# A change to a kernel

A Trainium2 kernel in raw Bass. Each change is traced through the code before it is run; then its result is given, and at the end why.

## The inputs

From the reference program:

~~~python
D_MODEL = 1024
BATCH = 1
SEQ = 256
DEPTH = 2
GRID_W = 64
CTX_LEN = 256
N_MIXERS = 2
N_CONV_LAYERS = (DEPTH + 1) // 2
N_ATTN_LAYERS = DEPTH // 2
CONV_CH = D_MODEL
CONV_WIDTH = 31
CONV_PAD = CONV_WIDTH // 2
HEAD_DIM = 64
N_HEADS = D_MODEL // HEAD_DIM
N_KV_HEADS = N_HEADS // 4
GROUP = N_HEADS // N_KV_HEADS
Q_DIM = N_HEADS * HEAD_DIM
KV_DIM = N_KV_HEADS * HEAD_DIM
WINDOW = 128
BLOCK = 128
ROPE_THETA = 10000.0
ROPE_PAIRS = HEAD_DIM // 4
N_EXPERTS = 16
N_GROUPS = 4
EXPERTS_PER_GROUP = N_EXPERTS // N_GROUPS
TOP_K = 2
D_EXPERT = D_MODEL // 2
EPS = 1e-6
NEG_INF = -1e30
kernel_name = "hybrid_conv_swa_moe_diffusion_block"
_drawn_inputs = setup_inputs
def setup_inputs(seed: int = 0) -> dict:
    key = jax.random.key(seed)
    ks = jax.random.split(key, 25)
    def nrm(k, shape, scale):
        return jax.random.normal(k, shape, jnp.float32) * scale
    d, f = D_MODEL, D_EXPERT
    return {
        "x": nrm(ks[0], (BATCH, SEQ, d), 1.0),
        "c": nrm(ks[1], (BATCH, d), 1.0),
        "ctx": nrm(ks[2], (BATCH, CTX_LEN, d), 1.0),
        "c_ctx": nrm(ks[3], (d,), 1.0),
        "w_mod": nrm(ks[4], (DEPTH, d, 6 * d), 0.5 * d ** -0.5),
        "b_mod": nrm(ks[5], (DEPTH, 6 * d), 0.02),
        "norm1_g": 1.0 + nrm(ks[6], (DEPTH, d), 0.02),
        "norm2_g": 1.0 + nrm(ks[7], (DEPTH, d), 0.02),
        "conv_w_pw1": nrm(ks[8], (N_CONV_LAYERS, d, 2 * CONV_CH), d ** -0.5),
        "conv_b_pw1": nrm(ks[9], (N_CONV_LAYERS, 2 * CONV_CH), 0.02),
        "conv_w_dw": nrm(ks[10], (N_CONV_LAYERS, CONV_WIDTH, CONV_CH), CONV_WIDTH ** -0.5),
        "conv_b_dw": nrm(ks[11], (N_CONV_LAYERS, CONV_CH), 0.02),
        "conv_ln_g": 1.0 + nrm(ks[12], (N_CONV_LAYERS, CONV_CH), 0.02),
        "conv_ln_b": nrm(ks[13], (N_CONV_LAYERS, CONV_CH), 0.02),
        "conv_w_pw2": nrm(ks[14], (N_CONV_LAYERS, CONV_CH, d), CONV_CH ** -0.5),
        "conv_b_pw2": nrm(ks[15], (N_CONV_LAYERS, d), 0.02),
        "attn_w_qkv": nrm(ks[16], (N_ATTN_LAYERS, d, Q_DIM + 2 * KV_DIM), d ** -0.5),
        "attn_w_o": nrm(ks[17], (N_ATTN_LAYERS, Q_DIM, d), Q_DIM ** -0.5),
        "attn_sink": nrm(ks[18], (N_ATTN_LAYERS, N_HEADS), 1.0),
        "router_w": nrm(ks[19], (d, N_EXPERTS), d ** -0.5),
        "router_b": nrm(ks[20], (N_EXPERTS,), 0.01),
        "moe_w_gate": nrm(ks[21], (DEPTH, N_EXPERTS, d, f), d ** -0.5),
        "moe_w_up": nrm(ks[22], (DEPTH, N_EXPERTS, d, f), d ** -0.5),
        "moe_w_down": nrm(ks[23], (DEPTH, N_EXPERTS, f, d), f ** -0.5),
        "final_g": 1.0 + nrm(ks[24], (d,), 0.02),
    }
def setup_inputs(seed=0):
    import zlib
    import numpy as np
    out = dict(_drawn_inputs(seed))
    spreads = {}
    factors = {'norm1_g': 5.793,
     'conv_b_pw1': 4.241,
     'conv_b_dw': 3.925,
     'conv_ln_g': 5.039,
     'conv_ln_b': 6.082,
     'conv_b_pw2': 2.725,
     'attn_sink': 8.0,
     'final_g': 2.852}
    for name, (base, spread) in spreads.items():
        noise = np.random.default_rng([zlib.crc32(name.encode()), seed]).standard_normal(out[name].shape)
        drawn = base * np.exp(spread * noise) if base else spread * noise
        out[name] = jnp.asarray(drawn.astype(out[name].dtype))
    for name, factor in factors.items():
        out[name] = (out[name] * factor).astype(out[name].dtype)
    return out
~~~

## The kernel

This version passes the check below. Parts that the changes do not touch are left out, as marked.

~~~python
import numpy as np
import concourse.bass as bass
from concourse import mybir
from contextlib import ExitStack
FP32 = mybir.dt.float32
I32 = mybir.dt.int32
ALU = mybir.AluOpType
ACT = mybir.ActivationFunctionType
AX = mybir.AxisListType
P = 128
D = 1024
KD = D // P
SEQ, CTX = 256, 256
NT = (SEQ + CTX) // P
NX = SEQ // P
HALF = 512
TAPS, PAD = 31, 15
DVE_TAPS = 27
HD, NH, NKV, GROUP = 64, 16, 4, 4
WINDOW = 128
GRID_W, ROPE_PAIRS, THETA = 64, 16, 10000.0
NE, NG, EPG = 16, 4, 4
# ... lines 23 to 25 left out
TILE = 64
NTOK = (NT * P, NX * P)
MAXJ = tuple(n // TILE for n in NTOK)
ROWS = (NE + (2 * NTOK[0] - NE) // TILE) * TILE + TILE
ROOM = ROWS + MAXJ[0] * TILE
MOD_THIRD = 2048
DMA_CREDIT = 16
CREDIT = 1
SLOTS, SLOTW = 3, 3 * D * F // P
RING = ((0, 1, 2), (1, 0, 2))
# ... lines 36 to 38 left out
def shape_constants():
    i = np.arange(P)
    ident = np.eye(P)
    before = (i[:, None] < i[None, :]) * 1.0
    ones = np.ones((P, P))
# ... lines 44 to 48 left out
    ang = np.stack([(tok // GRID_W).astype(np.float32)[:, None] * inv,
                    (tok % GRID_W).astype(np.float32)[:, None] * inv], axis=1)
    cos, sin = np.cos(ang), np.sin(ang)
    rope = np.concatenate([np.stack([cos, cos], 2).reshape(SEQ, HD),
                           np.stack([-sin, sin], 2).reshape(SEQ, HD)], axis=1)
# ... lines 54 to 60 stand in the diff
        self.eng, self.sem, self.base, self.n = eng, sem, base, 0
    def step(self, ins):
        self.n += 1
        ins.then_inc(self.sem, 1)
        self.eng.wait_ge(self.sem, self.base + self.n)
def backbone(nc, x, c, ctx_in, c_ctx, w_mod, b_mod, norm1_g, norm2_g, w_pw1, b_pw1, w_dw, b_dw, ln_g, ln_b,
# ... lines 67 to 69 left out
    xs_d = nc.dram_tensor("xs_d", [ROOM, D], FP32, kind="Internal").ap()
    x_src = [x[0, t * P:(t + 1) * P, :] for t in range(NX)] + [ctx_in[0, t * P:(t + 1) * P, :] for t in range(NX)]
    es = ExitStack()
    with es:
        def sb(name, shape, dt=FP32):
            return es.enter_context(nc.sbuf_tensor(name, shape, dt))
        def sem(name):
            return es.enter_context(nc.semaphore(name))
        W = sb("W", [P, SLOTS * SLOTW])
        R = W[:, 0:24576]
        V = W[:, 24576:32768]
        P1 = W[:, 32768:36864]
# ... lines 82 to 92 stand in the diff
        sg = sb("sg", [P, HALF])
        odd_sum = sb("odd_sum", [P, HALF])
        last_sum = sb("last_sum", [P, HALF])
        par = sb("par", [P, 9 * KD])
        b1_c = par[:, 0:2 * KD].rearrange("p (h m) -> p h m", h=2)
        bdw_c, lng_c, lnb_c = (par[:, (2 + i) * KD:(3 + i) * KD] for i in range(3))
# ... lines 99 to 105 stand in the diff
        spare = sb("spare", [P, 16])
        mod1 = sb("mod1", [P, 2, 2, 2, KD])
        A1 = sb("A1", [P, 2, 2, KD])
        zrow = sb("zrow", [P, HALF])
        ssq = sb("ssq", [P, NT])
        rstd = sb("rstd", [P, NT])
# ... lines 112 to 120 left out
        wt = sb("wt", [P, 2, NT])
        wsum = sb("wsum", [P, NT])
        slot_f = sb("slot_f", [P, 2, NT])
        slot = sb("slot", [P, 2, NT], I32)
# ... lines 125 to 129 left out
        bank = [es.enter_context(nc.psum_tensor(f"bank{i}", [P, HALF], FP32)) for i in range(8)]
        pw1 = R[:, 0:16384].rearrange("p (j h c m) -> p j h c m", j=KD, h=2, m=KD)
        pw2 = R[:, 16384:24576].rearrange("p (m n) -> p m n", m=KD)
        mod0_w = [R[:, 16384 + MOD_THIRD * k:16384 + MOD_THIRD * (k + 1)] for k in range(4)] + \
                 [V[:, MOD_THIRD * k:MOD_THIRD * (k + 1)] for k in range(4)]
        modk_w = [V[:, MOD_THIRD * q:MOD_THIRD * (q + 1)] for q in range(4)] + [E[:, :]]
# ... lines 136 to 142 stand in the diff
        A2b = [Vb[:, 2, :], Vb[:, 3, :]]
        B2b = [Vb[:, 4, :], Vb[:, 5, :]]
        G2b = [Vb[:, 6, :], Vb[:, 7, :]]
# ... lines 146 to 151 stand in the diff
        X = [P2[:, HALF * i:HALF * (i + 1)] for i in range(3)] + [E[:, 3 * HALF:4 * HALF]]
        XT = [P2[:, HALF * (3 + i):HALF * (4 + i)].rearrange("p (j h s) -> p j h s", j=4, h=2) for i in range(3)]
# ... lines 154 to 165 stand in the diff
        qT = E[:, :].rearrange("p (j t) -> p j t", j=KD)
        Sm = [R[:, 8192 + HALF * i:8192 + HALF * (i + 1)] for i in range(2)]
        Pm = [R[:, 9216 + HALF * i:9216 + HALF * (i + 1)] for i in range(2)]
        PT = [R[:, 10240 + HALF * i:10240 + HALF * (i + 1)] for i in range(2)]
# ... lines 170 to 176 left out
        small_in, par_in, first_in = sem("small_in"), sem("par_in"), sem("first_in")
        modb_zero, modb_in = sem("modb_zero"), sem("modb_in")
        mod0_in = [sem(f"mod0_in{i}") for i in range(4)]
        pw1_in, pw2_in = sem("pw1_in"), sem("pw2_in")
# ... lines 181 to 183 left out
        mod_row = sem("mod_row")
        mod_cols, mods_out = sem("mod_cols"), sem("mods_out")
        mod1_in, A1_ready = sem("mod1_in"), sem("A1_ready")
        vec_in, A2_ready = sem("vec_in"), sem("A2_ready")
        ssq_done, sqrt_done, xn_ready = sem("ssq_done"), sem("sqrt_done"), sem("xn_ready")
        xT_ps, hT_act, hT_dve = sem("xT_ps"), sem("hT_act"), sem("hT_dve")
        vpad_zero, last_ready, pool_order = sem("vpad_zero"), sem("last_ready"), sem("pool_order")
        g_ps, a_ps, sg_ready, v_ready, conv_done = sem("g_ps"), sem("a_ps"), sem("sg_ready"), sem("v_ready"), sem("conv_done")
        pw1_used, sum_ps, mean_ready = sem("pw1_used"), sem("sum_ps"), sem("mean_ready")
        dif_ready, sq_ready, sq_used, var_ps = sem("dif_ready"), sem("sq_ready"), sem("sq_used"), sem("var_ps")
        std_ready, z_ready, y_ready = sem("std_ready"), sem("z_ready"), sem("y_ready")
# ... lines 195 to 200 stand in the diff
        L = range(2)
        S2 = range(2)
# ... lines 203 to 211 left out
        further_x = sems("further_x")
        ov = {k: sem(f"further_{k}") for k in ("xt_ps", "xt", "gu", "silu", "h", "ht_ps", "ht", "y_ps", "y", "out")}
# ... lines 214 to 224 stand in the diff
        vec1_in, fin_in = sem("vec1_in"), sem("fin_in")
        out_ready, out_done = sem("out_ready"), sem("out_done")
# ... lines 227 to 235 left out
        def _(sp):
            for i in range(4):
                if i == 1:
                    for t in FIRST_ORDER:
                        sp.dma_start(xr[:, t, :], x_src[t]).then_inc(x_in[t], 16)
                for k in (2 * i, 2 * i + 1):
                    sp.dma_start(mod0_w[k], w_mod[0].rearrange("(p k) n -> p k n", k=KD)[:, k, 0:MOD_THIRD]).then_inc(mod0_in[i], 16)
            sp.dma_start(R[:, 0:16384], w_pw1[0].rearrange("(p j) n -> p (j n)", j=KD)).then_inc(pw1_in, 16)
            sp.wait_ge(mod_done, 1)
            with sp.Fori(0, KD) as k:
                w_k = [w_mod[l].rearrange("(p k) n -> k p n", k=KD) for l in L]
                sp.wait_ge(mod_used, k * 3 + CREDIT)
                sp.dma_start(V[:, 0:4096], w_k[0][bass.ds(k, 1), :, MOD_THIRD:3 * MOD_THIRD].rearrange("k p n -> (k p) n")).then_inc(modk_in[0], 16)
# ... lines 249 to 257 stand in the diff
                def load(w, e, dst, signal):
                    sp.dma_start(dst.rearrange("p (h n) -> p h n", h=2), w[bass.ds(e, 1)].rearrange("e p h n -> (e p) h n")).then_inc(signal, 16)
                def gate(e, slot):
                    load(wg_v[l], e, ring[slot][:, 0:4096], gu_in[slot])
                def up(e, slot):
                    load(wu_v[l], e, ring[slot][:, 4096:8192], gu_in[slot])
                def down(e, slot):
                    load(wd_v[l], e, ring[slot][:, 8192:12288], d_in[slot])
                at = RING[l]
                if l == 0:
                    sp.wait_ge(pw1_used, 1)
                else:
                    sp.wait_ge(proj_ps, 8)
                gate(0, at[0])
# ... lines 272 to 277 stand in the diff
                    sp.wait_ge(mix_ps, NT + NX)
                    gate(1, at[1])
                up(1, at[1])
                down(1, at[1])
                sp.wait_ge(h2_ready, NT if l == 0 else NT + NX)
                gate(2, at[2])
                up(2, at[2])
                sp.wait_ge(routed, l + 1)
                sp.wait_ge(x_tile[1], 32 * (PAIRS + 1) * l + 32)
                down(2, at[2])
                def refill(e, r):
                    before = e - SLOTS
                    s, slot = r % 2, at[r % SLOTS]
                    count(before, l)
# ... lines 292 to 302 stand in the diff
                        refill(SLOTS + 6 * e6 + r, r)
                refill(NE - 1, 0)
            moe_weights(0)
# ... lines 306 to 317 stand in the diff
            for t in range(NX):
                sp.wait_ge(out_ready, t + 1)
                sp.dma_start(out[0, t * P:(t + 1) * P, :], xr[:, t, :]).then_inc(out_done, 16)
            sp.wait_ge(out_done, 16 * NX)
        @block.gpsimd
        def _(pool):
            further = pool.alloc_register("further_pool")
            pool.reg_mov(further, 0)
# ... lines 326 to 331 stand in the diff
                nc.gpsimd.memset(cum[i][:, :], 0.0).then_inc(vpad_zero, 1)
            credits = [signal for signal in (v_ready, *h_ready, *ht_ready, *y_ready_m, ov["gu"], ov["y_ps"], ov["y"], mod_used)]
            for i, signal in enumerate(credits):
                nc.gpsimd.memset(spare[0:1, i:i + 1], 0.0).then_inc(signal, CREDIT)
            def bias_rows(slot0, third):
                for g in range(4):
                    src = b_mod[third // 3:third // 3 + 1, (third % 3) * MOD_THIRD + g * HALF:(third % 3) * MOD_THIRD + (g + 1) * HALF]
                    pool.dma_start(modb[32 * g:32 * g + 2, slot0, :], src.broadcast_to([2, HALF])).then_inc(modb_in, 16)
            for i, signal in enumerate((*y_out, ov["out"])):
                pool.dma_start(spare[0:1, 12 + i:13 + i], small_c[0:1, 0:1]).then_inc(signal, DMA_CREDIT)
# ... lines 342 to 348 stand in the diff
            until = pool.alloc_register("until")
            def wait_count(signal, count):
                pool.reg_mov(until, count)
                pool.wait_ge(routed, 1)
                pool.wait_ge(signal, until)
# ... lines 354 to 383 stand in the diff
            pool.wait_ge(mods_out, 64)
            shift_scale(1)
            vecs = [(G1b, 1, 0), (B2b, 1, D), (A2b, 2, 0)]
            for dst, third, off in vecs:
                for r in range(2):
                    pool.dma_start(dst[r], row(mod_d[third, r, off:off + D], P)).then_inc(vec_in, 16)
            pool.dma_start(n2b, row(norm2_g[0], P)).then_inc(vec_in, 16)
            pool.dma_start(b2b, row(b_pw2[0], P)).then_inc(vec_in, 16)
            nc.gpsimd.memset(zrow[:, :], 0.0).then_inc(xs_zero_src, 1)
            pool.wait_ge(xs_zero_src, 1)
            pool.dma_start(xs_d[0:ROWS, :].rearrange("(p a) (b n) -> p (a b) n", p=P, n=HALF),
                           zrow[:, :].unsqueeze(1).to_broadcast([P, ROWS // P * 2, HALF])).then_inc(xs_zero, 16)
            def moe_rows(l):
                nt = NTOK[l] // P
# ... lines 398 to 424 left out
                with pool.Fori(0, PAIRS) as i:
                    for s in S2:
# ... lines 427 to 441 left out
                        with pool.If(n > 0):
                            with pool.Fori(1, MAXJ[l]) as j:
                                with pool.If(j < n + 1):
                                    q = pool.snap(further)
                                    with pool.If(j < n):
                                        wait_count(ov["xt_ps"], q + 1)
                                        load_rows(X[2 + s], pool.snap(at + j * TILE + TILE), further_x[s])
                                    wait_count(ov["y"], q + 1 + CREDIT)
                                    store_rows(Y[2], pool.snap(at + j * TILE), ov["out"])
                                    pool.reg_add(further, further, 1)
                        further_rows(e + 2, s)
                for s in S2:
# ... lines 454 to 470 stand in the diff
            further = act.alloc_register("further_act")
            act.reg_mov(further, 0)
            order = Order(act, act_order)
# ... lines 474 to 479 left out
            act.dma_start(small[:, :], small_c).then_inc(small_in, 16)
# ... lines 481 to 512 left out
            for m in range(KD):
                act.wait_ge(z_ready, m + 1)
                nc.scalar.activation(u[:, m, :], u[:, m, :], ACT.Silu, bias=lnb_c[:, m:m + 1], scale=lng_c[:, m:m + 1]).then_inc(y_ready, 1)
            def second_norm(l, ts, base):
                for n, t in enumerate(ts):
                    act.wait_ge(mix_read, base + n + 1)
                    nc.scalar.activation(h2[:, t, :], xr[:, t, :], ACT.Square, accum_out=ssq[:, t:t + 1]).then_inc(ssq2_done, 1)
                    act.wait_ge(ssq2_done, base + n + 1)
                    nc.scalar.activation(rstd[:, t:t + 1], ssq[:, t:t + 1], ACT.Sqrt, bias=eps_t[:, 0:1], scale=1.0 / D).then_inc(sqrt2_done, 1)
                for n, t in enumerate(ts):
                    act.wait_ge(h2T_ps, base + n + 1)
                    for half in range(2):
                        last = nc.scalar.activation(h2T[l][:, 4 * half:4 * half + 4, t * P:(t + 1) * P],
# ... lines 526 to 531 stand in the diff
                act.wait_ge(routed, l + 1)
                with act.Fori(0, NE // 2) as i:
# ... lines 534 to 536 left out
                    for s in S2:
# ... lines 538 to 540 left out
                        nc.scalar.activation(Y[s], bank[2 + s][:, :], ACT.Copy).then_inc(y_ready_m[s], 1)
                        with act.If(n > 0):
                            with act.Fori(1, MAXJ[l]) as j:
                                with act.If(j < n + 1):
                                    q = act.snap(further)
                                    act.wait_ge(ov["gu"], q + 1 + CREDIT)
                                    nc.scalar.activation(H[s], bank[s][:, 0:256], ACT.Silu).then_inc(ov["silu"], 1)
                                    act.wait_ge(ov["y_ps"], q + 1 + CREDIT)
# ... lines 549 to 566 stand in the diff
                modulated(1, hT1, t, NT + t + 1)
            for n, (t, b) in enumerate(KV_BANKS):
                act.wait_ge(proj_ps, n + 1)
# ... lines 570 to 576 stand in the diff
            def probs(n):
                b, h = n // NH, n % NH
# ... lines 579 to 581 left out
                nc.scalar.activation(Pm[n % 2], Sm[n % 2], ACT.Exp, bias=stat[:, b, 1, h:h + 1],
                                     accum_out=stat[:, b, 0, h:h + 1]).then_inc(p_ready, 1)
            def probs_T(n):
# ... lines 585 to 587 left out
                nc.scalar.activation(PT[n % 2], bank[4 + 2 * (n % 2)][:, :], ACT.Copy).then_inc(pT_ready, 1)
# ... lines 589 to 595 left out
            for t in range(NX):
                for h in range(2):
                    act.wait_ge(oT_ps, 2 * t + h + 1)
# ... lines 599 to 610 stand in the diff
        def _(pe):
            further = pe.alloc_register("further_pe")
            pe.reg_mov(further, 0)
# ... lines 614 to 620 left out
            def rows_T(t, rows, signal):
                v = rows.rearrange("p (c j) -> p j c", j=KD)
                for j in range(KD):
                    last = nc.tensor.transpose(bank[2 * t + j // 4][:, (j % 4) * P:(j % 4 + 1) * P], v[:, j, :], ident)
                last.then_inc(signal, 1)
# ... lines 626 to 653 left out
            for m in range(KD):
# ... lines 655 to 669 left out
                if m:
                    pe.wait_ge(conv_done, m)
                    last = nc.tensor.matmul(bank[7][:, :], ones, u[:, m - 1, :], start=(m == 1), stop=False)
                if m == KD - 1:
                    last.then_inc(pw1_used, 1)
            pe.wait_ge(conv_done, KD)
            nc.tensor.matmul(bank[7][:, :], ones, u[:, KD - 1, :], start=False, stop=True).then_inc(sum_ps, 1)
            for m in range(KD):
# ... lines 678 to 687 stand in the diff
            def router(l, ts, base):
                for n, t in enumerate(ts):
# ... lines 690 to 699 stand in the diff
                for t in range(nt + 1):
                    own = [(ones, i) for i in range(min(t, nt))] + ([(before, t)] if t < nt else [])
# ... lines 702 to 711 left out
            def down(s, slot, signal):
# ... lines 713 to 722 left out
            def moe(l):
# ... lines 724 to 727 left out
                def experts(i, k, sixes):
                    slot = [RING[l][(2 * k + s) % SLOTS] for s in S2]
# ... lines 730 to 735 left out
                    for s in S2:
# ... lines 737 to 748 left out
                        with pe.If(n > 0):
                            with pe.Fori(1, MAXJ[l]) as j:
                                with pe.If(j < n + 1):
# ... lines 752 to 759 left out
                                    pe.wait_ge(ov["ht"], q + 1)
                                    pe.wait_ge(y_ready_m[s], PAIRS * l + i + 1 + CREDIT)
                                    pe.wait_ge(ov["y"], q + CREDIT)
# ... lines 763 to 768 left out
                for i in (6, 7):
                    experts(i, i % 3, 2)
# ... lines 771 to 785 stand in the diff
            for t, b, n0 in [(t, b, 2) for t, b in KV_BANKS] + [(t, b, h) for t, h, b in Q_BANKS]:
                for j in range(KD):
                    last = nc.tensor.matmul(bank[b][:, :], hT1[:, j, t * P:(t + 1) * P], wqkv[:, j, n0 * HALF:(n0 + 1) * HALF],
                                            start=(j == 0), stop=(j == KD - 1))
                last.then_inc(proj_ps, 1)
            for n, (t, b) in enumerate(KV_BANKS):
                pe.wait_ge(k_ready, n + 1)
                transposes(bank[b], [kd[:, t, k, :, :].rearrange("p u d -> p (u d)") for k in range(NKV)], kT_ps)
            for n, (t, h, b) in enumerate(Q_BANKS):
# ... lines 795 to 807 stand in the diff
                pe.wait_ge(pT_ready, n + 1)
                at = bank[4 * b + 1 + 2 * (h // 8)][:, (h % 8) * HD:(h % 8 + 1) * HD]
# ... lines 810 to 835 left out
        def _(dve):
            further = dve.alloc_register("further_dve")
            dve.reg_mov(further, 0)
            order = Order(dve, dve_order)
# ... lines 840 to 869 left out
            with dve.Fori(0, KD // 2) as mm:
                for b in range(2):
# ... lines 872 to 876 left out
                    dve.wait_ge(v_ready, m + 1 + CREDIT)
                    um = u[:, bass.ds(m, 1), :].rearrange("p m (s t) -> p (m s) t", s=2)
                    sums, taps_done = (um, odd_sum[:, :].rearrange("p (s t) -> p s t", s=2)), m * (DVE_TAPS + 1)
                    V_.tensor_scalar(sums[0], vpad[:, b, :, 0:SEQ], wdw[:, 0, bass.ds(m, 1)], bdw_c[:, bass.ds(m, 1)], ALU.mult, ALU.add).then_inc(conv_order, 1)
                    V_.tensor_scalar(sums[1], vpad[:, b, :, 1:1 + SEQ], wdw[:, 1, bass.ds(m, 1)], None, ALU.mult).then_inc(conv_order, 1)
                    for k in range(2, DVE_TAPS):
                        dve.wait_ge(conv_order, taps_done + k - 1)
                        V_.scalar_tensor_tensor(sums[k % 2], vpad[:, b, :, k:k + SEQ], wdw[:, k, bass.ds(m, 1)], sums[k % 2], ALU.mult, ALU.add).then_inc(conv_order, 1)
                    dve.wait_ge(conv_order, taps_done + DVE_TAPS)
                    V_.tensor_tensor(sums[0], sums[0], sums[1], ALU.add).then_inc(conv_order, 1)
                    dve.wait_ge(conv_order, taps_done + DVE_TAPS + 1)
                    dve.wait_ge(last_ready, m + 1)
# ... lines 889 to 901 stand in the diff
                V_.tensor_tensor(u[:, m, :], u[:, m, :], rs, ALU.mult).then_inc(z_ready, 1)
# ... lines 903 to 923 left out
            def route(l, nt):
# ... lines 925 to 959 left out
                V_.tensor_tensor(e3(msk), e3(oh[0]), e3(oh[1]), ALU.add).then_inc(mask_ready, 1)
                for i in range(2):
                    step(V_.tensor_tensor(t_b, e3(lg_s), e3(oh[i]), ALU.mult))
                    step(V_.tensor_reduce(wt[:, i, 0:nt], t_b, AX.X, ALU.add))
                ws = wsum[:, 0:nt]
                step(V_.tensor_tensor(ws, wt[:, 0, 0:nt], wt[:, 1, 0:nt], ALU.add))
# ... lines 966 to 972 stand in the diff
                step(V_.tensor_scalar(more[:, 0:NE], cnt_i[:, :], 0, None, ALU.max))
                step(V_.tensor_scalar(cum[0][:, 8:8 + NE], more[:, 0:NE], 1, None, ALU.add))
# ... lines 975 to 983 left out
                V_.tensor_copy(slot[:, :, 0:nt], slot_f[:, :, 0:nt]).then_inc(routed, 1)
                dve.wait_ge(routed, l + 1)
            def moe_dve(l):
# ... lines 987 to 991 left out
                with dve.Fori(0, NE // 2) as i:
# ... lines 993 to 995 left out
                    for s in S2:
# ... lines 997 to 1001 left out
                        with dve.If(n > 0):
                            with dve.Fori(1, MAXJ[l]) as j:
                                with dve.If(j < n + 1):
                                    q = dve.snap(further)
                                    dve.wait_ge(ov["xt_ps"], q + 1)
                                    xt_copy(2, s).then_inc(ov["xt"], 1)
                                    dve.wait_ge(ov["silu"], q + 1)
                                    V_.tensor_tensor(H[s], H[s], bank[s][:, 256:512], ALU.mult).then_inc(ov["h"], 1)
                                    dve.wait_ge(ov["ht_ps"], q + 1)
# ... lines 1011 to 1021 stand in the diff
            route(0, NT)
# ... lines 1023 to 1025 left out
            for t in range(NT):
                if t + 1 < NT:
# ... lines 1028 to 1034 stand in the diff
                modulated(1, hT1, t, NT + t + 1)
            def rotated(dst, raw, n, t, copies):
                a, b = rt[:, 0:n * HD], rt[:, n * HD:2 * n * HD] if copies else None
# ... lines 1038 to 1113 left out
~~~

## The check

Each version is built for the chip and then run in the instruction-level simulator with its race detector on. The run must end, and the outputs must be finite and agree with the reference within bounds. A version can fail by a data race, a semaphore race, a deadlock, NaN or inf, wrong values, a read of memory that it has not written, or a refusal by the build. The simulator fills memory that was never written with NaN and refuses most reads of bytes that still belong to an earlier tile. The race detector takes semaphore waits and drains, with what follows from them, as order. Queue order serves between TensorE's matmuls and transposes, except in the row-tile case below; on another engine it does not order a compute instruction's write after an earlier compute instruction's read, whatever the distance. It also counts as data races, when nothing orders them, two engines on one PSUM bank and 32-partition quadrant, reads included; two matmuls from different row tiles of one tiling mode into one bank and quadrant; and two Pool instructions in which different Q7 cores both read or both write the same 16 partitions, the cores being counted from each operand's start partition. A wait on an engine's compute instruction covers its earlier compute instructions. Most reads of SBUF or PSUM bytes last written under another tensor's name are refused, padding included.

## Change 1, to the kernel above

~~~diff
--- before.py
+++ after.py
@@ -54,7 +54,8 @@
     rope = rope.reshape(NX, P, 2 * HD).transpose(1, 0, 2)
     down = np.concatenate([np.broadcast_to(NE - np.arange(NE), (P, NE)),
                            np.broadcast_to(NG - np.arange(NG), (P, NG))], axis=1)
-    small = np.concatenate([ident, before, ones, rope.reshape(P, -1), down], axis=1)
+    stack = (i[:, None] % 32 == np.arange(NE)[None, :]) * 1.0
+    small = np.concatenate([ident, before, ones, rope.reshape(P, -1), down, stack], axis=1)
     return small.astype(np.float32), mask.reshape(P, -1).astype(np.float32)
 class Order:
     def __init__(self, eng, sem, base=0):
@@ -82,11 +83,12 @@
         E = sb("E", [P, 2048])
         P2 = sb("P2", [P, 4096])
         xr = sb("xr", [P, NT, D])
-        small = sb("small", [P, 3 * P + NX * 2 * HD + NE + NG])
+        small = sb("small", [P, 3 * P + NX * 2 * HD + 2 * NE + NG])
         ident, before, ones = small[:, 0:P], small[:, P:2 * P], small[:, 2 * P:3 * P]
         rope = small[:, 3 * P:3 * P + NX * 2 * HD].rearrange("p (t s d) -> p t s d", t=NX, s=2)
         down_e = small[:, 3 * P + NX * 2 * HD:3 * P + NX * 2 * HD + NE]
         down_g = small[:, 3 * P + NX * 2 * HD + NE:3 * P + NX * 2 * HD + NE + NG]
+        stack4 = small[:, 3 * P + NX * 2 * HD + NE + NG:]
         cT = sb("cT", [P, 2, KD])
         cs = sb("cs", [P, KD, 32])
         vpad = sb("vpad", [P, 2, 2, SEQ + 2 * PAD])
@@ -99,7 +101,7 @@
         n1_c = par[:, 5 * KD:7 * KD].rearrange("p (l m) -> p l m", l=2)
         bmod_c = par[:, 7 * KD:9 * KD].rearrange("p (v m) -> p v m", v=2)
         wdw = sb("wdw", [P, TAPS, KD])
-        rw = sb("rw", [P, KD, NE])
+        rw = sb("rw", [P, KD, 32])
         rb = sb("rb", [P, NE])
         sink_b = sb("sink_b", [P, NH])
         eps_t = sb("eps_t", [P, 1])
@@ -136,7 +138,7 @@
         hT0 = P1[:, :].rearrange("p (j t) -> p j t", j=KD)
         xn0 = P2[:, :].rearrange("p (t d) -> p t d", t=NT)
         u = P2[:, :].rearrange("p (m t) -> p m t", m=KD)
-        modb = P1[:, 0:5 * HALF].rearrange("p (q n) -> p q n", q=5)
+        modb = R[:, 16384:16384 + 5 * HALF].rearrange("p (q n) -> p q n", q=5)
         mean, rs, sq0 = (P1[:, HALF * i:HALF * (i + 1)] for i in range(5, 8))
         Vb = V[:, :].rearrange("p (v d) -> p v d", v=8)
         G1b = [Vb[:, 0, :], Vb[:, 1, :]]
@@ -146,6 +148,7 @@
         n2b, b2b = E[:, 0:D], E[:, D:2 * D]
         h2 = P1[:, :].rearrange("p (t d) -> p t d", t=NT)
         h2T = [P2[:, :].rearrange("p (j t) -> p j t", j=KD), E[:, :].rearrange("p (j t) -> p j t", j=KD)]
+        logitT = sg
         ring = [W[:, s * SLOTW:(s + 1) * SLOTW] for s in range(SLOTS)]
         gu_w = [w[:, 0:8192].rearrange("p (g k f) -> p g k f", g=2, k=8) for w in ring]
         d_w = [w[:, 8192:12288].rearrange("p (k n) -> p k n", k=4) for w in ring]
@@ -154,12 +157,12 @@
         H = [P2[:, 3072 + 256 * i:3072 + 256 * (i + 1)] for i in range(2)]
         HT = [P2[:, 3584 + 256 * i:3584 + 256 * (i + 1)].rearrange("p (j h s) -> p j h s", j=2, h=2) for i in range(2)]
         Y = [E[:, HALF * i:HALF * (i + 1)] for i in range(3)]
-        comb = P1[:, :].rearrange("p (t d) -> p t d", t=4)
+        comb = [w[:, D * i:D * (i + 1)] for w in (P1, R[:, 0:4096]) for i in range(4)]
         hT1 = P2[:, :].rearrange("p (j t) -> p j t", j=KD)
         wqkv = R[:, 12288:24576].rearrange("p (j n) -> p j n", j=KD)
         wo = R[:, 0:8192].rearrange("p (j n) -> p j n", j=KD)
         kd = P1[:, 0:2048].rearrange("p (t k u d) -> p t k u d", t=NT, k=NKV, u=2)
-        kT = P1[:, 2048:4096].rearrange("p (k n) -> p k n", k=NKV)
+        kT = [w[:, 2048:4096].rearrange("p (k n) -> p k n", k=NKV) for w in (P1, P2)]
         vv = V[:, 4096:5120].rearrange("p (t n) -> p t n", t=NT)
         qr = V[:, 5120:7168].rearrange("p (t n) -> p t n", t=NX)
         rt = V[:, 7168:8192]
@@ -195,6 +198,7 @@
         mix_ps, mix_read = sem("mix_ps"), sem("mix_read")
         ssq2_done, sqrt2_done = sem("ssq2_done"), sem("sqrt2_done")
         h2_ready, h2T_ps, h2T_ready, logit_ps = sem("h2_ready"), sem("h2T_ps"), sem("h2T_ready"), sem("logit_ps")
+        logitT_ps, logitT_ready = sem("logitT_ps"), sem("logitT_ready")
         sig_ready, mask_ready, rank_ps = sem("sig_ready"), sem("mask_ready"), sem("rank_ps")
         routed, scattered = sem("routed"), sem("scattered")
         xs_zero_src, xs_zero = sem("xs_zero_src"), sem("xs_zero")
@@ -214,11 +218,12 @@
         USES = [[len(range(RING[0].index(s), NE, SLOTS)) * l for s in range(SLOTS)] for l in range(2)]
         PAIRS = NE // 2
         moe_done = [sem(f"moe_done{l}") for l in L]
-        got, comb_read = [sem(f"got{i}") for i in range(2)], sem("comb_read")
+        got = [sem(f"got{t}") for t in range(NT)]
         scaled = sem("scaled")
         comb_done = sem("comb_done")
         qkv_in, wo_in, mask_in = sem("qkv_in"), sem("wo_in"), sem("mask_in")
         proj_ps, v_copied, k_ready, kT_ps, kT_ready = sem("proj_ps"), sem("v_copied"), sem("k_ready"), sem("kT_ps"), sem("kT_ready")
+        kT_zero = sem("kT_zero")
         q_ready, qT_ps, qT_ready = sem("q_ready"), sem("qT_ps"), sem("qT_ready")
         s_ps, s_ready, p_ready, pT_ps, pT_ready, o_ps = (sem(n) for n in ("s_ps", "s_ready", "p_ready", "pT_ps", "pT_ready", "o_ps"))
         sinkarg, sinkexp, o_ready, oT_ps, oT_ready = (sem(n) for n in ("sinkarg", "sinkexp", "o_ready", "oT_ps", "oT_ready"))
@@ -249,9 +254,10 @@
                 sp.wait_ge(mod_used, k * 3 + CREDIT)
                 sp.dma_start(V[:, 4096:8192], w_k[1][bass.ds(k, 1), :, 0:2 * MOD_THIRD].rearrange("k p n -> (k p) n")).then_inc(modk_in[1], 16)
                 sp.dma_start(E[:, :], w_k[1][bass.ds(k, 1), :, 2 * MOD_THIRD:3 * MOD_THIRD].rearrange("k p n -> (k p) n")).then_inc(modk_in[2], 16)
-            sp.dma_start(R[:, 16384:24576], w_pw2[0].rearrange("(p m) n -> p (m n)", m=KD)).then_inc(pw2_in, 16)
+            pw2_rows = w_pw2[0].rearrange("(p m) n -> p m n", m=KD)
+            sp.dma_start(pw2[:, 3:, :], pw2_rows[:, 3:, :]).then_inc(pw2_in, 16)
             extra = sp.alloc_register("further_sp")
-            sp.reg_mov(extra, 0)
+            sp.reg_mov(extra, CREDIT)
             def count(e, l):
                 sp.reg_add(extra, extra, sp.value_load(more[0:1, bass.ds(e, 1)], min_val=0, max_val=MAXJ[l] - 1))
             def moe_weights(l):
@@ -272,6 +278,8 @@
                 up(0, at[0])
                 down(0, at[0])
                 if l == 0:
+                    sp.wait_ge(mods_out, 64)
+                    sp.dma_start(pw2[:, 0:3, :], pw2_rows[:, 0:3, :]).then_inc(pw2_in, 16)
                     gate(1, at[1])
                     sp.wait_ge(mix_ps, NT)
                 else:
@@ -292,11 +300,11 @@
                     served = sp.snap(extra)
                     done = PAIRS * l + (before // 2 if isinstance(e, int) else 3 * e6 + r // 2) + 1
                     sp.wait_ge(gu_ps[s], done)
-                    sp.wait_ge(ov["gu"], served + CREDIT)
+                    sp.wait_ge(ov["gu"], served)
                     gate(e, slot)
                     up(e, slot)
                     sp.wait_ge(d_ps[s], done)
-                    sp.wait_ge(ov["y_ps"], served + CREDIT)
+                    sp.wait_ge(ov["y_ps"], served)
                     down(e, slot)
                 with sp.Fori(0, 2) as e6:
                     for r in range(6):
@@ -306,12 +314,12 @@
             count(NE - 3, 0)
             served = sp.snap(extra)
             sp.wait_ge(d_ps[1], PAIRS - 1)
-            sp.wait_ge(ov["y_ps"], served + CREDIT)
+            sp.wait_ge(ov["y_ps"], served)
             sp.dma_start(R[:, 12288:24576], w_qkv[0].rearrange("(p j) n -> p (j n)", j=KD)).then_inc(qkv_in, 16)
             count(NE - 2, 0)
             count(NE - 1, 0)
             sp.wait_ge(moe_done[0], 1)
-            sp.wait_ge(got[1], 32)
+            sp.wait_ge(xT_ps, 2 * NT)
             sp.dma_start(wo, w_o[0].rearrange("(j p) n -> p j n", p=P)).then_inc(wo_in, 16)
             sp.dma_start(mask.rearrange("p b n -> p (b n)"), mask_c).then_inc(mask_in, 16)
             moe_weights(1)
@@ -326,6 +334,7 @@
             nc.gpsimd.memset(cs[:, :, :], 0.0).then_inc(cs_zero, 1)
             nc.gpsimd.memset(eps_t[:, :], EPS).then_inc(cs_zero, 1)
             nc.gpsimd.memset(vpad[:, :, :, :], 0.0).then_inc(vpad_zero, 1)
+            nc.gpsimd.memset(rw[:, :, NE:32], 0.0).then_inc(vpad_zero, 1)
             nc.gpsimd.memset(more[:, :], 0).then_inc(vpad_zero, 1)
             nc.gpsimd.memset(first[:, :], 0).then_inc(vpad_zero, 1)
             for i in range(2):
@@ -342,7 +351,7 @@
             loads = [(bdw_c, b_dw[0].rearrange("(p m) -> p m", m=KD)),
                      (lng_c, ln_g[0].rearrange("(p m) -> p m", m=KD)), (lnb_c, ln_b[0].rearrange("(p m) -> p m", m=KD)),
                      (wdw[:, :, :], w_dw[0].rearrange("k (p m) -> p k m", m=KD)),
-                     (rw[:, :, :], router_w.rearrange("(p m) e -> p m e", m=KD)),
+                     (rw[:, :, 0:NE], router_w.rearrange("(p m) e -> p m e", m=KD)),
                      (rb[:, :], row(router_b, P)), (sink_b[:, :], row(sink[0], P))]
             for dst, src in loads:
                 pool.dma_start(dst, src).then_inc(par_in, 16)
@@ -354,30 +363,25 @@
             def shift_scale(l):
                 pool.dma_start(mod1[:, l].rearrange("p r v j -> p (r v) j"),
                                mod_d[3 * l].rearrange("r (v p j) -> p (r v) j", v=2, j=KD)).then_inc(mod1_in, 16)
-            with pool.Fori(0, KD // 2) as mm:
-                for b in range(2):
-                    m = 2 * mm + b
-                    sums = [t_[:, :].rearrange("p (s t) -> p s t", s=2) for t_ in (last_sum, zrow)]
-                    n = [m * (2 * (TAPS - DVE_TAPS) - 2)]
-                    def step(ins):
-                        n[0] = n[0] + 1
-                        ins.then_inc(pool_order, 1)
-                        pool.wait_ge(pool_order, n[0])
-                    pool.wait_ge(v_ready, m + 1 + CREDIT)
-                    for k in range(DVE_TAPS, TAPS):
-                        tap = nc.gpsimd.tensor_scalar(sums[k > DVE_TAPS], vpad[:, b, :, k:k + SEQ], wdw[:, k, bass.ds(m, 1)], None, ALU.mult)
-                        step(tap)
-                        if k > DVE_TAPS:
-                            tap = nc.gpsimd.tensor_tensor(sums[0], sums[0], sums[1], ALU.add)
-                            if k < TAPS - 1:
-                                step(tap)
-                    tap.then_inc(last_ready, 1)
-                    pool.wait_ge(conv_done, m + 1)
-            pool.wait_ge(pw1_used, 1)
+            pool.wait_ge(mod_cols, 1)
             nc.gpsimd.memset(modb[:, :, :], 0.0).then_inc(modb_zero, 1)
             pool.wait_ge(modb_zero, 1)
             for third in range(1, 6):
                 bias_rows(third - 1, third)
+            order = Order(pool, pool_order)
+            sums = [t_[:, :].rearrange("p (s t) -> p s t", s=2) for t_ in (last_sum, zrow)]
+            for m in range(KD):
+                def tap(k):
+                    return vpad[:, m % 2, :, k:k + SEQ], wdw[:, k, m:m + 1]
+                pool.wait_ge(v_ready, m + 1 + CREDIT)
+                order.step(nc.gpsimd.tensor_scalar(sums[0], *tap(DVE_TAPS), None, ALU.mult))
+                for k in range(DVE_TAPS + 1, TAPS):
+                    order.step(nc.gpsimd.tensor_scalar(sums[1], *tap(k), None, ALU.mult))
+                    add = nc.gpsimd.tensor_tensor(sums[0], sums[0], sums[1], ALU.add)
+                    if k < TAPS - 1:
+                        order.step(add)
+                add.then_inc(last_ready, 1)
+                pool.wait_ge(conv_done, m + 1)
             pool.wait_ge(mod_row, 2)
             for g in range(4):
                 pool.dma_start(mod_d[1:6, :, g * HALF:(g + 1) * HALF].rearrange("q r n -> r q n"), modb[32 * g:32 * g + 2, :, :]).then_inc(mods_out, 16)
@@ -454,17 +458,19 @@
                     pool.wait_ge(y_out[s], 32 * PAIRS * (l + 1) + DMA_CREDIT)
                 wait_count(ov["out"], 32 * pool.snap(further) + DMA_CREDIT)
                 for t in range(nt):
-                    b = t % 2
-                    if t >= 2:
-                        pool.wait_ge(xT_ps, NT + t - 1)
                     for k in range(2):
-                        pool.indirect_dma_start(comb[:, 2 * b + k, :], None, xs_d[0:ROWS, :],
-                                                bass.IndirectOffsetOnAxis(ap=slot[:, k, t:t + 1].bitcast(mybir.dt.uint32), axis=0)).then_inc(got[b], 16)
+                        pool.indirect_dma_start(comb[2 * t + k], None, xs_d[0:ROWS, :],
+                                                bass.IndirectOffsetOnAxis(ap=slot[:, k, t:t + 1].bitcast(mybir.dt.uint32), axis=0)).then_inc(got[t], 16)
                     if l == 0 and t == 1:
                         for dst, src in [(G1n, mod_d[4, 0, 0:D]), (B2n, mod_d[4, 0, D:2 * D]), (A2n, mod_d[5, 0, 0:D]),
                                          (n2n, norm2_g[1])]:
                             pool.dma_start(dst, row(src, P)).then_inc(vec1_in, 16)
             moe_rows(0)
+            pool.wait_ge(xn_ready, 2 * NT)
+            pool.wait_ge(xT_ps, 2 * NT)
+            nc.gpsimd.memset(kT[0][HD:P, :, :], 0.0).then_inc(kT_zero, 1)
+            pool.wait_ge(proj_ps, 8)
+            nc.gpsimd.memset(kT[1][0:HD, :, :], 0.0).then_inc(kT_zero, 1)
             moe_rows(1)
         @block.scalar
         def _(act):
@@ -526,6 +532,8 @@
                                                     bank[2 * t + half][:, :].rearrange("p (j t) -> p j t", j=4), ACT.Copy)
                     last.then_inc(h2T_ready, 1)
                 nt = len(ts)
+                act.wait_ge(logitT_ps, l + 1)
+                nc.scalar.activation(logitT[:, 0:nt * P], bank[0][:, 0:nt * P], ACT.Copy).then_inc(logitT_ready, 1)
                 act.wait_ge(logit_ps, l + 1)
                 nc.scalar.activation(lg_s[:, 0:nt, :], bank[0][:, 0:nt * NE].rearrange("p (t e) -> p t e", t=nt), ACT.Sigmoid).then_inc(sig_ready, 1)
             def moe_act(l):
@@ -549,18 +557,17 @@
                                     act.wait_ge(ov["out"], q * 32 + DMA_CREDIT)
                                     nc.scalar.activation(Y[2], bank[2 + s][:, :], ACT.Copy).then_inc(ov["y"], 1)
                                     act.reg_add(further, further, 1)
-            def combine_act(t, n):
-                b = t % 2
-                act.wait_ge(got[b], 32 * n)
-                nc.scalar.activation(comb[:, 2 * b, :], comb[:, 2 * b, :], ACT.Copy, scale=wt[:, 0, t:t + 1]).then_inc(scaled, 1)
+            def combine_act(l, t):
+                act.wait_ge(got[t], 32 * (l + 1))
+                nc.scalar.activation(comb[2 * t], comb[2 * t], ACT.Copy, scale=wt[:, 0, t:t + 1]).then_inc(scaled, 1)
             second_norm(0, range(NT), 0)
             moe_act(0)
-            combine_act(0, 1)
+            combine_act(0, 0)
             for t in range(NT):
                 if t + 1 < NT:
-                    combine_act(t + 1, (t + 1) // 2 + 1)
+                    combine_act(0, t + 1)
                 act.wait_ge(comb_done, t + 1)
-                nc.scalar.activation(comb[:, 2 * (t % 2) + 1, :], xr[:, t, :], ACT.Square, accum_out=ssq[:, t:t + 1]).then_inc(ssq_done, 1)
+                nc.scalar.activation(comb[2 * t + 1], xr[:, t, :], ACT.Square, accum_out=ssq[:, t:t + 1]).then_inc(ssq_done, 1)
                 act.wait_ge(ssq_done, NT + t + 1)
                 nc.scalar.activation(rstd[:, t:t + 1], ssq[:, t:t + 1], ACT.Sqrt, bias=eps_t[:, 0:1], scale=1.0 / D).then_inc(sqrt_done, 1)
                 act.wait_ge(A1_ready, 2)
@@ -570,7 +577,10 @@
                 nc.scalar.activation(vv[:, t, :], bank[b][:, 256:512], ACT.Copy).then_inc(v_copied, 1)
             for n, (t, b) in enumerate(KV_BANKS):
                 act.wait_ge(kT_ps, n + 1)
-                nc.scalar.activation(kT[:, :, t * P:(t + 1) * P], bank[b][:, :].rearrange("p (k t) -> p k t", k=NKV), ACT.Copy).then_inc(kT_ready, 1)
+                for odd in range(2):
+                    half = slice(HD * odd, HD * (odd + 1))
+                    last = nc.scalar.activation(kT[odd][half, :, t * P:(t + 1) * P], bank[b][half, :].rearrange("p (k t) -> p k t", k=NKV), ACT.Copy)
+                last.then_inc(kT_ready, 1)
             for n, (t, h, b) in enumerate(Q_BANKS):
                 act.wait_ge(qT_ps, n + 1)
                 nc.scalar.activation(qT[:, 4 * h:4 * h + 4, t * P:(t + 1) * P], bank[b][:, :].rearrange("p (k t) -> p k t", k=4), ACT.Copy).then_inc(qT_ready, 1)
@@ -599,12 +609,12 @@
                     nc.scalar.activation(oT[:, 4 * h:4 * h + 4, t * P:(t + 1) * P], bank[4 * t + 2 * h + 1][:, :].rearrange("p (k t) -> p k t", k=4), ACT.Copy).then_inc(oT_ready, 1)
             second_norm(1, range(NX), NT)
             moe_act(1)
-            combine_act(0, NT // 2 + 1)
+            combine_act(1, 0)
             for t in range(NX):
                 if t + 1 < NX:
-                    combine_act(t + 1, NT // 2 + 1)
+                    combine_act(1, t + 1)
                 act.wait_ge(comb_done, NT + t + 1)
-                nc.scalar.activation(comb[:, 2 * t + 1, :], xr[:, t, :], ACT.Square, accum_out=ssq[:, t:t + 1]).then_inc(ssq_done, 1)
+                nc.scalar.activation(comb[2 * t + 1], xr[:, t, :], ACT.Square, accum_out=ssq[:, t:t + 1]).then_inc(ssq_done, 1)
                 act.wait_ge(ssq_done, 2 * NT + t + 1)
                 nc.scalar.activation(rstd[:, t:t + 1], ssq[:, t:t + 1], ACT.Sqrt, bias=eps_t[:, 0:1], scale=1.0 / D).then_inc(sqrt_done, 1)
         @block.tensor
@@ -678,10 +688,12 @@
                 pe.wait_ge(sq_ready, m + 1)
                 last = nc.tensor.matmul(bank[7][:, :], ones, [sq0, sg[:, :]][m % 2], start=(m == 0), stop=(m == KD - 1))
                 last.then_inc(sq_used if m < KD - 1 else var_ps, 1)
-            def project(lhs, rhs, ts):
+            def project(lhs, rhs, ts, ready=None):
                 for t in ts:
                     for half in range(2):
                         for j in range(KD):
+                            if ready and t == ts[0] and half == 0:
+                                pe.wait_ge(ready, j + 1)
                             last = nc.tensor.matmul(bank[2 * t + half][:, :], lhs[:, j, t * P:(t + 1) * P],
                                                     rhs[:, j, half * HALF:(half + 1) * HALF], start=(j == 0), stop=(j == KD - 1))
                     last.then_inc(mix_ps, 1)
@@ -690,10 +702,16 @@
                     pe.wait_ge(h2_ready, base + n + 1)
                     rows_T(t, h2[:, t, :], h2T_ps)
                 pe.wait_ge(h2T_ready, base + len(ts))
+                pe.wait_ge(par_in, 16 * 7)
+                pe.wait_ge(vpad_zero, 6)
+                for r in range(2):
+                    for g in range(4):
+                        last = nc.tensor.matmul(bank[0][32 * g:32 * g + 32, 0:len(ts) * P], rw[:, 4 * r + g, :],
+                                                h2T[l][:, 4 * r + g, :], start=(r == 0), stop=(r == 1))
+                last.then_inc(logitT_ps, 1)
+                pe.wait_ge(logitT_ready, l + 1)
                 for t in ts:
-                    for j in range(KD):
-                        last = nc.tensor.matmul(bank[0][:, t * NE:(t + 1) * NE], h2T[l][:, j, t * P:(t + 1) * P], rw[:, j, :],
-                                                start=(j == 0), stop=(j == KD - 1))
+                    last = nc.tensor.matmul(bank[0][:, t * NE:(t + 1) * NE], logitT[:, t * P:(t + 1) * P], stack4, start=True, stop=True)
                 last.then_inc(logit_ps, 1)
                 pe.wait_ge(mask_ready, l + 1)
                 nt = len(ts)
@@ -771,15 +789,14 @@
                 pe.wait_ge(y_ready_m[0], PAIRS * (l + 1) + CREDIT)
                 pe.wait_ge(y_ready_m[1], PAIRS * (l + 1) + CREDIT)
                 nc.tensor.transpose(bank[6][:, 0:P], ident, ident).then_inc(moe_done[l], 1)
-            pe.wait_ge(y_ready, KD)
             pe.wait_ge(mod_row, 2)
-            pe.wait_ge(pw2_in, 16)
-            project(u, pw2, range(NT))
+            pe.wait_ge(pw2_in, 32)
+            project(u, pw2, range(NT), y_ready)
             router(0, range(NT), 0)
             moe(0)
             for t in range(NT):
                 pe.wait_ge(xn_ready, NT + t + 1)
-                rows_T(t, comb[:, 2 * (t % 2), :], xT_ps)
+                rows_T(t, comb[2 * t], xT_ps)
             pe.wait_ge(hT_act, 2 * NT)
             pe.wait_ge(hT_dve, 2 * NT)
             pe.wait_ge(qkv_in, 16)
@@ -795,13 +812,13 @@
                 pe.wait_ge(q_ready, n + 1)
                 transposes(bank[b], [qr[:, t, (4 * h + i) * P:(4 * h + i + 1) * P] for i in range(4)], qT_ps)
             pe.wait_ge(kT_ready, NT)
+            pe.wait_ge(kT_zero, 2)
             pe.wait_ge(qT_ready, 4)
             def scores(n):
                 b, h = n // NH, n % NH
-                r = (h % 2) * HD
                 if n >= 2:
                     pe.wait_ge(s_ready, n - 1)
-                nc.tensor.matmul(bank[2 * (n % 2)][:, :], qT[r:r + HD, h // 2, b * P:(b + 1) * P], kT[r:r + HD, h // GROUP, :],
+                nc.tensor.matmul(bank[2 * (n % 2)][:, :], qT[:, h // 2, b * P:(b + 1) * P], kT[h % 2][:, h // GROUP, :],
                                  start=True, stop=True).then_inc(s_ps, 1)
             def values(n):
                 b, h = n // NH, n % NH
@@ -889,13 +906,14 @@
                     V_.tensor_tensor(sums[0], sums[0], last_sum[:, :].rearrange("p (s t) -> p s t", s=2), ALU.add).then_inc(conv_done, 1)
                     dve.wait_ge(conv_done, m + 1)
             dve.wait_ge(conv_done, KD)
+            dve.wait_ge(modb_in, 64 * 5)
+            dve.wait_ge(pw1_used, 1)
+            for q in range(5):
+                last = V_.tensor_tensor(modb[:, q, :], bank[q][:, :], modb[:, q, :], ALU.add)
+            last.then_inc(mod_row, 1)
             dve.wait_ge(mean_ready, 1)
             for m in range(KD):
                 V_.tensor_tensor(u[:, m, :], u[:, m, :], mean, ALU.subtract).then_inc(dif_ready, 1)
-            dve.wait_ge(modb_in, 64 * 5)
-            for q in range(5):
-                last = V_.tensor_tensor(modb[:, q, :], bank[q][:, :], modb[:, q, :], ALU.add)
-            last.then_inc(mod_row, 1)
             dve.wait_ge(std_ready, 1)
             step(V_.reciprocal(rs, rs))
             for m in range(KD):
@@ -966,7 +984,7 @@
                 step(V_.reciprocal(ws, ws))
                 step(V_.tensor_tensor(wt[:, :, 0:nt], wt[:, :, 0:nt], ws.unsqueeze(1).to_broadcast([P, 2, nt]), ALU.mult))
                 dve.wait_ge(rank_ps, l + 1)
-                dve.wait_ge(vpad_zero, 5)
+                dve.wait_ge(vpad_zero, 6)
                 ranks, total = bank[1][:, 0:nt * NE].rearrange("p (t e) -> p t e", t=nt), bank[1][:, nt * NE:(nt + 1) * NE]
                 step(V_.tensor_scalar(cnt_i[:, :], total, -1.0, None, ALU.add))
                 step(V_.tensor_single_scalar(cnt_i[:, :], cnt_i[:, :], TILE.bit_length() - 1, ALU.arith_shift_right))
@@ -1011,11 +1029,10 @@
                                     V_.tensor_copy(HT[s].rearrange("p j h s -> p (j h s)"), bank[6 + s][:, 0:256]).then_inc(ov["ht"], 1)
                                     dve.reg_add(further, further, 1)
             def combine(l, t, n, G2):
-                b = t % 2
                 dve.wait_ge(scaled, n)
-                step(V_.scalar_tensor_tensor(comb[:, 2 * b + 1, :], comb[:, 2 * b + 1, :], wt[:, 1, t:t + 1], comb[:, 2 * b, :], ALU.mult, ALU.add))
-                step(V_.tensor_tensor(comb[:, 2 * b + 1, :], comb[:, 2 * b + 1, :], G2, ALU.mult))
-                V_.tensor_tensor(xr[:, t, :], xr[:, t, :], comb[:, 2 * b + 1, :], ALU.add).then_inc(comb_done, 1)
+                step(V_.scalar_tensor_tensor(comb[2 * t + 1], comb[2 * t + 1], wt[:, 1, t:t + 1], comb[2 * t], ALU.mult, ALU.add))
+                step(V_.tensor_tensor(comb[2 * t + 1], comb[2 * t + 1], G2, ALU.mult))
+                V_.tensor_tensor(xr[:, t, :], xr[:, t, :], comb[2 * t + 1], ALU.add).then_inc(comb_done, 1)
             for t in range(NT):
                 residual(0, t, t + 1, G1b[t // NX])
                 second_norm(t, t + 1, A2b[t // NX], B2b[t // NX])
@@ -1028,7 +1045,7 @@
                     combine(0, t + 1, t + 2, G2b[(t + 1) // NX])
                 dve.wait_ge(sqrt_done, 1 + t + 1)
                 step(V_.reciprocal(rstd[:, t:t + 1], rstd[:, t:t + 1]))
-                V_.tensor_scalar(comb[:, 2 * (t % 2), :], xr[:, t, :], rstd[:, t:t + 1], None, ALU.mult).then_inc(xn_ready, 1)
+                V_.tensor_scalar(comb[2 * t], xr[:, t, :], rstd[:, t:t + 1], None, ALU.mult).then_inc(xn_ready, 1)
                 if t == NT - 1:
                     dve.wait_ge(vec1_in, 16 * 4)
                     step(V_.scalar_tensor_tensor(A2n, A2n, 1.0, n2n, ALU.add, ALU.mult))
~~~

### Trace

1. The hunks, in order.
   - `small` gains a 16-column `stack`, viewed as `stack4`.
   - `rw` grows to [P, KD, 32].
   - `modb` moves from P1 to R[16384:18944].
   - `logitT` aliases `sg`.
   - `comb` becomes eight 1024-wide slices, P1 then R[0:4096].
   - `kT` becomes two tensors, P1[2048:4096] and P2[2048:4096].
   - Semaphores: `logitT_ps`, `logitT_ready` and `kT_zero` appear, `got` grows to four, `comb_read` goes.
   - SP splits the `pw2` load, starts `extra` at CREDIT and swaps a `got[1]` wait for `xT_ps`.
   - Pool adds the `rw` memset, moves the `modb` work, unrolls the taps, gathers without waits and zeroes `kT` halves.
   - ACT, PE and DVE get a new logit path, combine indices, padded scores and an earlier `mod_row`.

2. `modb` in R. Its bytes are 16384 to 16384 + 2560 = 18944. The early load `pw2[:, 3:, :]` begins at 16384 + 3·1024 = 19456, so the two are disjoint. The late load `pw2[:, 0:3, :]` covers 16384 to 19456 and follows `sp.wait_ge(mods_out, 64)`; four stores of 16 make 64, so the DMA reads of `modb` are over. PE waits `pw2_in, 32`, both loads in full. Earlier bytes there are `mod0_w[0]` and `mod0_w[1]`; the memset now waits `mod_cols, 1`. The increment of `mod_cols` is left out; by name it follows the first modulation row, whose matmuls read those weights. Nothing printed contradicts that.

3. Can SP's new wait close a cycle? `mods_out` needs `mod_row` 2, which needs DVE past `conv_done` 8, `modb_in` 320 and `pw1_used`. Pool issues 5·4 bias DMAs of 16, which is 320, before its taps. PE gives `pw1_used` at m = 7 after `conv_done` 7. SP's mod loop ends before this point. None of these needs anything SP issues after the wait, so there is no cycle.

4. Does DVE read banks 0 to 4 too early? It used to follow `mean_ready`; now it follows `pw1_used`, on the bank 7 matmul at m = 7 that comes after lines 655 to 669. The printed PE text between that loop and `project` has only bank 7 matmuls, so modulation matmuls precede the increment, and a wait on an engine's compute instruction covers its earlier compute instructions. `project` writes bank 0 only after `mod_row, 2`.

5. `project` with `ready=y_ready`: in t = 0, half 0, j = 0 waits 1, j = 3 waits 4 and j = 7 waits 8; every later matmul comes after 8. `u[:, j, :]` is final after its Silu. Bank 7 was read for the variance before any `y_ready`, and `project` reaches it only at t = 3. The order stands.

6. Pool taps. Per m the steps are 1 + 2 + 2 + 1 = 6, matching the old base `m * 6`. The last add carries only `last_ready`. The next m rewrites `sums[0]` after `conv_done` m + 1, and DVE gives that after waiting `last_ready`; so the unstepped add is covered for `sums[1]` too.

7. Zero padding of `rw`. Pool memsets columns 16:32 while the DMA fills 0:16; the bytes are disjoint. The memsets on `vpad_zero` are now vpad, rw, more, first and two cum, which is 6; DVE and PE wait 6. PE also waits `par_in, 112`, the seven loads printed.

8. New logits. For l = 0, r = 0, g = 0..3 writes bank 0 partitions 32g to 32g + 31, columns 0:512, with `start`; r = 1 adds chunks 4 to 7. The four groups share a bank, but the Trainium skill's PSUM page makes the cleared region bank times quadrant, so one start does not clear another's bits. These are column tiles with full K = 128, so no second row tile enters. The product with `stack4` sums partitions 32g + e over g, and rows 16:32 of each quadrant are zero on both sides. That is the old sum. For l = 1, N is 256, which is E's width per chunk.

9. Bank 0 handover: transposes are evacuated before `h2T_ready`; ACT copies to `logitT` after `logitT_ps`; PE rewrites bank 0 after `logitT_ready`; the sigmoid waits `logit_ps`. `sg` held squares last read by PE before `var_ps`, all earlier on PE. ACT and PE alternate without a cycle.

10. `comb` in R[0:4096], l = 0. Expert 15 uses slot 0, whose gate weights are exactly W[0:4096]. Are they still read? Pool waits both `y_out` totals and `ov["out"]`; each store follows a Y copy, that follows the down matmul, and earlier PE reads come with it. For the later `wo` load, SP waits `xT_ps` 8: PE's read of `comb[6]` needs `xn_ready` 8, which follows `sqrt_done`, ACT's Square into `comb[7]` and DVE's adds. Every user of R[0:4096] has ended.

11. Gather counts: `got[t]` receives two increments of 16 per layer, so 32·(l + 1) is exact: 32 for t = 0..3, then 64 for t = 0, 1. Layer 1 uses only `comb[0..3]`, P1, as before. The dropped `xT_ps` waits guarded slot reuse, which no longer occurs.

12. `kT[0]` zeroing at P1[2048:4096], partitions 64:128, overlays `comb[2]` and `comb[3]`. `xT_ps` 8 covers PE's reads; `xn_ready` 8 covers DVE and, through `sqrt_done`, ACT's Square. ACT's copy fills partitions 0:64 only.

13. `kT[1]` at P2[2048:4096] overlays `hT1`. The memset waits `proj_ps` 8, four KV plus four Q groups, so all reads of `hT1` are over. ACT's half 64:128 waits `kT_ps`, whose transposes follow the projections on PE. PE waits `kT_zero, 2`, so no half is read unwritten. In moe(1), XT, H and HT reuse these bytes only after PE signals behind the score matmuls. The homes of `oT` and `mask` are in lines 170 to 176, left out.

14. Score values: `qT` has even heads on 0:64 and odd on 64:128. `kT[h % 2]` is zero on the other half, so K = 128 gives the same product. `kd` has two copies, so both halves hold the key.

15. `extra` starts at 1, so `served` already holds the credit in all three waits, layer 1 included. Space grows by 64 + 512 bytes per partition; the printed tensors come to about 208,000 bytes of about 212,800, and the small left-out ones prevent a full sum.

16. Forecast. No fault was found. The riskiest new access is the zeroing of `kT[1]` over `hT1`, closed by `pool.wait_ge(proj_ps, 8)` and `pe.wait_ge(kT_zero, 2)`. Left open are the unseen `mod_cols` increment, the P2 neighbours and the last bytes of space. The version is expected to pass.

Verdict before the run: it passes the check (chance of passing: 81 in 100).

### Result

The version passed the check.

## Why change 1 passed

A near version failed with a data race:

~~~text
PsumBankConflict: PSUM bank conflict (core 0): DVE READ(bank0) and the earlier PE WRITE(bank0) both use PSUM bank 0, partitions 0-31, and nothing orders them: the earlier instruction is PE instruction #371 and engine DVE is only synchronized with PE instructions through #370.
Prior Instruction I-3108 :  PE Matmult wait:S[modk_in0]>=128 out=[dt.float32@bank0_set:[[512, 32], [1, 512]]] in=[dt.float32@W_set+24576:[[36864, 128], [1, 512]], dt.float32@cs_set+224:[[256, 128], [1, 32]]] start_tensor_calc=False stop_tensor_calc=True tile_size=(128, 32) tile_position=(0, 0) 
[cut]
~~~

From that version to this one (the hunks that bear on the fault; 4 others are left out):

~~~diff
--- before.py
+++ after.py
@@ -913,4 +908,5 @@
             dve.wait_ge(conv_done, KD)
             dve.wait_ge(modb_in, 64 * 5)
+            dve.wait_ge(pw1_used, 1)
             for q in range(5):
                 last = V_.tensor_tensor(modb[:, q, :], bank[q][:, :], modb[:, q, :], ALU.add)
~~~

The change moves DVE's read of the modulation sums, `V_.tensor_tensor(modb[:, q, :], bank[q][:, :], modb[:, q, :], ALU.add)`, ahead of `dve.wait_ge(mean_ready, 1)`. That wait had covered PE's last modulation matmuls, since the mean follows PE's later bank 7 sums. At the new place `conv_done` and `modb_in` come from DVE itself and from DMAs and do not cover PE's last writes to banks 0 to 4.

`dve.wait_ge(pw1_used, 1)` keeps it right. `last.then_inc(pw1_used, 1)` sits on the bank 7 matmul at `m == KD - 1`, issued after the modulation matmuls, and a wait on an engine's compute instruction covers its earlier compute instructions.

The near version lacks that line. Its message names DVE's read of bank 0 against PE #371, a Matmult into bank 0 at `tile_position=(0, 0)` that waits on `modk_in0`, with DVE synchronized only through #370. The rule is the check's: two engines on one PSUM bank and quadrant need an order. The PSUM page of the Trainium skill says hardware does not arbitrate this and raises `PSUM_COLLISION`. The four other hunks between the two versions are not printed here; the message names only DVE's read of bank 0 and PE's write to it.

The trace in hindsight. Step 4 decided it: it asked whether DVE reads banks 0 to 4 too early and closed on `pw1_used`, the line the near version lacks. It rested on left-out lines 655 to 669; the message shows a modulation matmul just beyond DVE's earlier sync, and the pass bears out that `pw1_used` covers it. Step 2 rested on the unseen `mod_cols` increment, step 13 on unseen lines 170 to 176, step 15 on an incomplete space sum; the pass settles all three for the simulator and build.

To carry over. When a PSUM read moves ahead of a wait, find which matmul that wait had covered, and check that a wait left before the read covers the last write to those banks, as one signalled by that matmul or a later one does.
